# A change to a kernel

A Trainium2 kernel in raw Bass. Each change is traced through the code before it is run; then its result is given, and at the end why.

## The inputs

From the reference program:

~~~python
D_MODEL = 1024
BATCH = 1
SEQ = 256
DEPTH = 2
CTX_LEN = 256
GRID_W = 64
N_EVEN = (DEPTH + 1) // 2
N_ODD = DEPTH // 2
EPS = 1e-6
MLA_HEADS = 8
QK_NOPE = 64
QK_ROPE = 32
QK_HEAD = QK_NOPE + QK_ROPE
V_HEAD = 64
Q_LORA = 384
KV_LORA = 256
ROPE_BASE = 10000.0
Q_BLOCK = 128
FNET_GROUPS = 4
FNET_GROUP_W = 128
FNET_W = FNET_GROUPS * FNET_GROUP_W
CONF_GROUPS = 4
CONF_W = 512
CONF_WIDTH = 31
SC_W = 512
SC_WIDTH = 3
D_FF = -(-8 * D_MODEL // (3 * 256)) * 256
EVEN_KV_END = Q_LORA + KV_LORA + QK_ROPE
EVEN_IN = EVEN_KV_END + FNET_W
EVEN_MIX = MLA_HEADS * V_HEAD + FNET_W
ODD_IN = 2 * CONF_W + 3 * SC_W
ODD_MIX = CONF_W + SC_W
DEPTH_2 = 1
N_MIXERS = 2
N_MOD = 6
NORM_EPS = 1e-6
NA_HEADS = 16
NA_HEAD_DIM = D_MODEL // NA_HEADS
NA_WIN_H = 8
NA_WIN_W = 16
HY_FILTER_WIDTH = 64
HY_EMB_DIM = 33
HY_BANDS = (HY_EMB_DIM - 1) // 2
HY_SHORT_WIDTH = 3
HY_DECAY_TARGET = 1e-2
HY_SHORT_DECAY_PCT = 0.3
HY_LONG_DECAY_PCT = 1.5
D_FF_2 = 2816
FFN_CONV_WIDTH = 3
def setup_inputs(seed=0):
    out = dict(first_inputs(seed))
    for name, value in second_inputs(seed + 1).items():
        if name != "x":
            out[name + "_2"] = value
    return out
def setup_inputs(seed=0):
    import zlib
    import numpy as np
    out = dict(_drawn_inputs(seed))
    spreads = {}
    factors = {'ctx': 4.611,
     'a_q_ln_g': 8.0,
     'a_kv_ln_g': 8.0,
     'a_w_uq': 2.678,
     'a_w_uk': 2.957,
     'a_q_norm_g': 8.0,
     'a_k_norm_g': 8.0,
     'b_conf_dw_b': 8.0,
     'b_conf_ln_g': 7.388,
     'b_conf_ln_b': 8.0,
     'l0_norm1_2': 8.0,
     'l0_na_q_gain_2': 8.0,
     'l0_na_k_gain_2': 8.0,
     'l0_na_rpb_2': 8.0,
     'l0_ffn_conv_b_2': 31.669,
     'l0_norm2_2': 8.0}
    for name, (base, spread) in spreads.items():
        noise = np.random.default_rng([zlib.crc32(name.encode()), seed]).standard_normal(out[name].shape)
        drawn = base * np.exp(spread * noise) if base else spread * noise
        out[name] = jnp.asarray(drawn.astype(out[name].dtype))
    for name, factor in factors.items():
        out[name] = (out[name] * factor).astype(out[name].dtype)
    return out
~~~

## The kernel

This version passes the check below. Parts that the changes do not touch are left out, as marked.

~~~python
import math
from contextlib import ExitStack
import numpy as np
import concourse.bass as bass
from concourse import mybir
P = 128
D = 1024
KT = D // P
T = 256
F_FF = 2816
FT = F_FF // P
EPS = 1e-6
LAYERS = 3
MODS = 6 * KT
MLA_H, NOPE, ROPE_D, QK, VH = 8, 64, 32, 96, 64
QL_T, KVL_T, FN_T = 3, 2, 4
CONF_K, SC_K, CG = 31, 3, 4
NA_H, NA_D, GRID_W, WIN = 16, 64, 64, 16
ROWS = T // GRID_W
# ... lines 20 to 22 left out
BLK = KT * P
RING = 6
AGRP = 4
LEAD = 4
# ... lines 27 to 29 left out
BIASES = 4
W_IN0, N_IN0 = 0, 10
W_UQ, N_UQ = 10, 3
W_UK, W_UV, W_OUT0 = 13, 14, 15
W_FF0 = W_OUT0 + KT
W_IN1, N_IN1 = W_FF0 + 3 * FT, 20
W_OUT1 = W_IN1 + N_IN1
W_FF1 = W_OUT1 + KT
# ... lines 38 to 40 left out
W_OUT2 = W_V2 + KT
# ... lines 42 to 54 stand in the diff
def columns(sizes):
# ... lines 56 to 68 left out
STATS, N_STAT = columns(
    [(("norm", n), 2) for n in range(8)] + [("kv", 4), ("ql", 2), ("mq", 2 * MLA_H), ("mk", 4 * MLA_H), ("conf", 2 * CG)]
    + [(("qk", j), 8 if j < 8 else 4) for j in range(16)])
SQ_ORDER = (0, 1, 5, 2, 3, 4, 6, 7)
# ... lines 73 to 108 left out
def program(nc, weights, ada, xt_in, ctx1_in, ctx2_in, params_in, consts_in, rpb_in, out_t):
    fp, fr = mybir.dt.float32, mybir.dt.float32r
    ALU, ACT, AX = mybir.AluOpType, mybir.ActivationFunctionType, mybir.AxisListType
    MUL, ADD, SUB = ALU.mult, ALU.add, ALU.subtract
    ctx = ExitStack()
    with ctx:
        def sb(name, shape, dt=fp):
            return ctx.enter_context(nc.sbuf_tensor(name, shape, dt))
        def sem(name):
            return ctx.enter_context(nc.semaphore(name))
        w_raw = sb("w_raw", [P, RING, BLK])
        w_hi = sb("w_hi", [P, RING, BLK], fr)
        w_lo = sb("w_lo", [P, RING, BLK], fr)
        a_raw = sb("a_raw", [P, AGRP, BLK])
# ... lines 123 to 127 left out
        cs = sb("cs", [P, LAYERS, KT, 2])
        mods = sb("mods", [P, LAYERS, MODS, 2])
# ... lines 130 to 132 left out
        stat = sb("stat", [P, N_STAT])
# ... lines 134 to 142 left out
        vals = sb("vals", [P, 4, D])
# ... lines 144 to 155 left out
        def pc(name, j=0, n=1):
            c0, _ = PARAMS[name]
            return par[:, c0 + j:c0 + j + n]
# ... lines 159 to 171 left out
        vals0 = vals[:, :, 512:1024]
# ... lines 173 to 177 left out
        csq = work[:, 512:1536].rearrange("p (g t) -> p g t", g=CG)
# ... lines 179 to 184 stand in the diff
        s_par, s_con, s_x, s_ctx = sem("params_loaded"), sem("consts_loaded"), sem("x_loaded"), sem("ctx_loaded")
        w_loaded = [sem(f"w_loaded{i}") for i in range(RING)]
        a_loaded = [sem(f"a_loaded{i}") for i in range(AGRP)]
        hi_done, split_done, w_used = sem("w_hi_done"), sem("w_split_done"), sem("w_used")
        a_used = sem("ada_block_used")
        full = [sem(f"bank{i}_full") for i in range(8)]
        cs_ready, mod_ready, gain_ready = sem("cond_ready"), sem("mods_ready"), sem("gain_ready")
        const_ready, pads_ready = sem("const_ready"), sem("pads_ready")
        added, pool_taps = sem("squares_added"), sem("pool_taps")
# ... lines 194 to 199 stand in the diff
        lat_ready, lsq_ready, ltmp_ready = sem("latents_ready"), sem("latent_sq"), sem("latent_scaled")
        lhi_ready, llo_ready = sem("latent_hi"), sem("latent_lo")
        f1_ready, o_hi, o_lo = sem("dft1_ready"), sem("mix_hi"), sem("mix_lo")
        v_ready = sem("values_ready")
        usq_ready, unit_ready, head_ready = sem("unit_sq"), sem("unit_gained"), sem("head_ready")
# ... lines 205 to 210 left out
        bias_ready, bias_used = sem("bias_masked"), sem("bias_used")
# ... lines 212 to 215 left out
        tiles, last_taken, made_count = {}, [None] * 8, [0] * 8
        def place_tile(name, b, taken, made=None):
            if made is None:
                made_count[b] += 1
                made = (full[b], made_count[b])
            tiles[name] = (b, made, last_taken[b])
            last_taken[b] = taken
        def used(w):
            return (w_used, w + 1)
        def place_stat(name, b):
            place_tile(("sum", name), b, (root_ready, STAT_ORDER.index(name) + 1))
# ... lines 227 to 234 stand in the diff
        place_stat("ql", 5)
# ... lines 236 to 249 left out
        def place_attention(name, heads, at0, o0):
            for n in range(2 * heads):
                place_tile((name, "sc", n), (0, 1, 7)[n % 3], (exp_ready, at0 + n + 1))
                place_tile((name, "tr", n), 2 + n % 2, (pT_ready, at0 + n + 1))
            for p in range(heads // 2):
# ... lines 255 to 268 stand in the diff
            for s in range(2):
                place_tile(("up", layer, s), 4 + s, (ff_mul, FT * (layer + 1) + s + 1), used(-1))
# ... lines 271 to 273 left out
        for j in range(N_IN1):
            g = j // 2
# ... lines 276 to 281 stand in the diff
        for half in range(2):
            place_tile(("inv", "conf", half), 4 + half, (cn_ready, half + 1))
# ... lines 284 to 289 left out
        for half in range(2):
            for t in range(4):
                place_tile(("v2", half, t), t, (v_ready, 4 + 4 * half + t + 1),
# ... lines 293 to 299 stand in the diff
            b, _, before = tiles[name]
# ... lines 301 to 303 left out
        def wait_tile(eng, name):
            b, made, _ = tiles[name]
            eng.wait_ge(*made)
            return bank[b]
        def row_of(n):
# ... lines 309 to 314 stand in the diff
        POOLED = [7, 7, 7, 4, 7, 7, 4, 7]
        def sq_of(n):
            return tmp if n in (1, 5) else sq
        MOD_GROUPS = [4, 4, 10, 16, 22, 28, 28, 34]
# ... lines 319 to 375 stand in the diff
                sp.dma_start(out_t[:, tiles_of, :], xT[:, tiles_of, :]).then_inc(stored, 16)
            sp.wait_ge(stored, 32)
        @block.gpsimd
        def _(pool):
# ... lines 380 to 382 left out
            def load_bias(h):
                if h >= BIASES:
                    pool.wait_ge(bias_used, h - (BIASES - 1))
                src = bass.AP(rpb_in.tensor, h * TOEP * DRS + (GRID_W - 1) * DRS,
                              [[1, 2], [-DRS, GRID_W], [1, GRID_W * DRS]])
                pool.dma_start(bias[:, h % BIASES, :, :].rearrange("p c d -> p (c d)"), src)\
                    .then_inc(b_loaded[h % BIASES], 16)
            def add_squares(n):
                v, at = sq_of(n), KT * SQ_ORDER.index(n)
                for k in range(1, POOLED[n]):
                    pool.wait_ge(sq_ready, at + k + 1)
                    nc.gpsimd.tensor_tensor(v[:, 0, :], v[:, 0, :], v[:, k, :], ADD).then_inc(added, 1)
                    pooled[0] += 1
                    if k + 1 < POOLED[n]:
                        pool.wait_ge(added, pooled[0])
            def mask_bias(h):
                pool.wait_ge(b_loaded[h % BIASES], 16 * (h // BIASES + 1))
# ... lines 400 to 421 stand in the diff
                pool.wait_ge(taps_made, m + 1)
                if k > 1:
# ... lines 424 to 431 stand in the diff
                if h >= BIASES:
                    mask_bias(h)
            add_squares(7)
        @block.scalar
        def _(act):
# ... lines 437 to 453 left out
            def root(name, width, bias=eps):
                b = wait_tile(act, ("sum", name))
                c0, c1 = STATS[name]
# ... lines 457 to 464 stand in the diff
                    act.wait_ge((s_x, s_ctx)[n], 16)
# ... lines 466 to 481 left out
            def project_out(w0, n):
# ... lines 483 to 491 left out
                warm(ACT.Sqrt)
# ... lines 493 to 499 stand in the diff
                    if j >= 2:
                        act.wait_ge(pv_done, at0 + 2 * (j - 1))
                    nc.scalar.copy(probT[:, j % 2, e, :, :], b[:, :].rearrange("p (k q) -> p k q", k=4))\
                        .then_inc(pT_ready, 1)
                def out_hi(p):
                    b = wait_tile(act, (name, "o", p))
                    nc.scalar.copy(h_hi[:, p, 0:T], b[:, 0:T]).then_inc(o_hi, 1)
                for j in range(heads):
                    for n in (2 * j, 2 * j + 1):
                        if n >= 2:
                            turned(n - 2)
                        b = wait_tile(act, (name, "sc", n))
                        act.wait_ge(nmax_ready, at0 + n + 1)
                        if n >= PROBS:
# ... lines 514 to 521 stand in the diff
                        out_hi((j - 3) // 2)
                for n in (2 * heads - 2, 2 * heads - 1):
                    turned(n)
                out_hi(heads // 2 - 1)
            def ffn(layer):
                w0, g0 = (W_FF0, W_FF1, W_FF2)[layer], FT * layer
                split_to(w0 + LEAD - 1)
                def turn(i, splits_on=True):
# ... lines 530 to 532 left out
                    def activate(s):
# ... lines 534 to 537 left out
                        else:
# ... lines 539 to 541 left out
                            nc.scalar.copy(gpad[:, s, 1:T + 1], bank[b][:, 0:T]).then_inc(ff_pad, 1)
                    def gelu(s):
                        act.wait_ge(ff_cv, 6 * i + 3 * (s + 1))
                        nc.scalar.activation(act_f[:, s, :], cv[:, s, 2, :], ACT.Gelu, bias=taps[:, s, 3:4])\
                            .then_inc(ff_act, 1)
# ... lines 547 to 568 stand in the diff
                hi_next[0] = w0 + 3 * FT + LEAD
            act.wait_ge(s_par, 16)
# ... lines 571 to 576 left out
            for g in range(1, 4):
# ... lines 578 to 597 stand in the diff
            act.wait_ge(lat_ready, N_IN0 - 1)
# ... lines 599 to 614 left out
            for g in range(FN_T):
                b = wait_tile(act, ("dft2", g))
                nc.scalar.copy(h_hi[:, 4 + g, 0:T], b[:, 0:T]).then_inc(o_hi, 1)
# ... lines 618 to 633 stand in the diff
            warm(ACT.Sqrt)
# ... lines 635 to 653 left out
            for j in range(N_IN1):
# ... lines 655 to 660 stand in the diff
                    b = wait_tile(act, ("in1", j))
# ... lines 662 to 704 left out
            for half in range(2):
                split_to(W_V2 + 4 * half + 3 + LEAD - 1)
                for t in range(4):
# ... lines 708 to 714 stand in the diff
        def _(dve):
# ... lines 716 to 725 left out
            def split_to(w):
                while lo_next[0] <= min(w, N_W - 1):
                    n = lo_next[0]
# ... lines 729 to 735 stand in the diff
                nc.vector.tensor_tensor(dst, bank[6][:, 0:2 * AGRP].rearrange("p (m c) -> p m c", c=2),
                                        b.unsqueeze(2).broadcast_to([P, AGRP, 2]), ADD).then_inc(mod_ready, 1)
# ... lines 738 to 741 left out
            def norm(n):
# ... lines 743 to 749 left out
                if n == 5:
# ... lines 751 to 757 stand in the diff
                inv = wait_tile(dve, ("inv", n))
                def scale(k):
                    nc.vector.scalar_tensor_tensor(out=tmp[:, k, :], in0=v[:, k, :], scalar=gain[:, k:k + 1],
                                                   in1=inv[:, 0:T], op0=MUL, op1=MUL).then_inc(tmp_ready, 1)
                scale(0)
                scale(1)
                for k in range(KT):
# ... lines 765 to 767 left out
# ... lines 768 to 774 stand in the diff
                        h, t = 2 * (n // 4) + n % 2, n // 2 % 2
                        if t == 0:
                            dve.wait_ge(bias_ready, h + 1)
                        m0 = 3 + 2 * t
                        ins = nc.vector.tensor_tensor(
                            b[:, T:2 * T].rearrange("p (r c) -> p r c", r=ROWS),
                            b[:, T:2 * T].rearrange("p (r c) -> p r c", r=ROWS),
                            bias[:, h % BIASES, :, m0 - ROWS + 1:m0 + 1][:, :, ::-1].rearrange("p c r -> p r c"), ADD)
                        step(ins)
                        if t == 1:
                            dve.sem_inc(bias_used, 1)
                        nc.vector.tensor_reduce(nmax[:, n:n + 1], b[:, :], AX.X, ALU.max, negate=True)\
                            .then_inc(nmax_ready, 1)
                    else:
                        step(nc.vector.tensor_reduce(nmax[:, n:n + 1], b[:, :], AX.X, ALU.max, negate=True))
                        c = STATS["mq"][0] + row_of(n)
                        nc.vector.tensor_tensor(nmax[:, n:n + 1], nmax[:, n:n + 1], stat[:, c:c + 1], MUL)\
                            .then_inc(nmax_ready, 1)
                def out_lo(p):
                    b = wait_tile(dve, (name, "o", p))
                    dve.wait_ge(o_hi, o0 + p + 1)
                    nc.vector.tensor_tensor(h_lo[:, p, 0:T], b[:, 0:T], h_hi[:, p, 0:T].bitcast(fp), SUB)\
                        .then_inc(o_lo, 1)
                for j in range(heads):
                    for n in (2 * j, 2 * j + 1):
                        maximum(n)
                    for n in (2 * j, 2 * j + 1):
                        dve.wait_ge(exp_ready, at0 + n + 1)
# ... lines 803 to 817 stand in the diff
# ... lines 818 to 822 left out
            def ffn(layer):
                w0, g0 = (W_FF0, W_FF1, W_FF2)[layer], FT * layer
# ... lines 825 to 870 left out
                if layer == 2:
                    turn(FT // 2 - 1, splits_on=False)
# ... lines 873 to 879 stand in the diff
                        j = 2 * b4 + e
                        nc.vector.scalar_tensor_tensor(out=xT[:, j, :], in0=b[:, e * T:(e + 1) * T],
                                                       scalar=mods[:, layer, 5 * KT + j, 0:1], in1=xT[:, j, :],
                                                       op0=MUL, op1=ADD).then_inc(x_updated, 1)
# ... lines 884 to 903 left out
            for j in range(N_IN0):
                split_to(W_IN0 + j + LEAD)
                if j == 9:
                    b = wait_tile(dve, ("in0", j))
                    dve.wait_ge(krsq_ready, 1)
                    dve.wait_ge(s_con, 16)
                    step(nc.vector.tensor_scalar(rope_k[NOPE:QK, :], b[NOPE:QK, :], pc("k_norm")[NOPE:QK, :], None, MUL))
                    ops = rotate(rope_k[NOPE:QK, T:2 * T], b[QK:P, T:2 * T], pc("k_norm")[QK:P, :], T)
# ... lines 912 to 919 stand in the diff
            ada_take(ADA_LATENT[0])
# ... lines 921 to 943 left out
            for u in range(4):
# ... lines 945 to 948 left out
                ops = rotate(q[NOPE:QK, :], b[QK:P, :], pc("q_norm")[QK:P, :], 2 * T)
# ... lines 950 to 957 stand in the diff
                for e in range(2):
                    rows = slice(e * NOPE, (e + 1) * NOPE)
# ... lines 960 to 967 stand in the diff
            for h in range(MLA_H):
# ... lines 969 to 975 stand in the diff
# ... lines 976 to 1056 left out
            for j in range(17):
# ... lines 1058 to 1066 left out
                if j:
# ... lines 1068 to 1072 left out
                    nc.vector.scalar_tensor_tensor(out=dst, in0=dst, scalar=1.0 if i < 8 else NA_D ** -0.5,
# ... lines 1074 to 1080 stand in the diff
            ffn(2)
        @block.tensor
        def _(pe):
# ... lines 1084 to 1087 left out
            def wtile(w, c0, n):
                return w_hi[:, w % RING, c0:c0 + n], w_lo[:, w % RING, c0:c0 + n]
# ... lines 1090 to 1110 stand in the diff
                ins.then_inc(ada_turned, 1)
            def sums(name, tiles_of, select):
                b = write_tile(pe, ("sum", name))
# ... lines 1114 to 1119 left out
            def spread(name, cols, m=P):
                b = write_tile(pe, name)
                for t, c in enumerate(cols):
                    ins = nc.tensor.matmul(b[0:m, t * P:(t + 1) * P], c, ident, start=True, stop=True)
# ... lines 1124 to 1129 stand in the diff
                ks = [0, *range(POOLED[n], KT)]
# ... lines 1131 to 1168 left out
            def xs(h, k):
# ... lines 1170 to 1176 stand in the diff
                        q, k = rows(2 * (j // 2) + n % 2)
                        t = j % 2
                        nc.tensor.matmul(b[:, :], q[:, t * P:(t + 1) * P], k, start=True, stop=True)\
                            .then_inc(full_of((name, "sc", n)), 1)
                def turn(n):
                    b = write_tile(pe, (name, "tr", n))
                    pe.wait_ge(prob_ready, at0 + n + 1)
                    for kt in range(4):
                        ins = nc.tensor.transpose(b[:, kt * P:(kt + 1) * P], prob[:, n % PROBS, kt * P:(kt + 1) * P],
                                                  ident)
                    ins.then_inc(full_of((name, "tr", n)), 1)
                def weigh(j):
                    p, t = j // 2, j % 2
                    pe.wait_ge(pT_ready, at0 + 2 * j + 2)
                    b = write_tile(pe, (name, "o", p)) if t == 0 else bank[tiles[(name, "o", p)][0]]
                    for kt in range(4):
                        for e in range(2):
                            ins = nc.tensor.matmul(b[e * VH:(e + 1) * VH, t * P:(t + 1) * P], values(2 * p + e, kt),
                                                   probT[:, j % 2, e, kt, :], start=(kt == 0), stop=(kt == 3))
                            if kt == 3:
                                ins.then_inc(pv_done, 1)
                scores(0)
                for j in range(heads):
                    if j + 1 < heads:
# ... lines 1201 to 1212 stand in the diff
# ... lines 1213 to 1219 left out
            def ffn(layer):
                w0, g0 = (W_FF0, W_FF1, W_FF2)[layer], FT * layer
# ... lines 1222 to 1272 left out
            for g in range(4):
                ada_rows(g)
                if g == 0:
                    pe.wait_ge(s_con, 16)
# ... lines 1277 to 1282 stand in the diff
                if j == 7:
                    pe.wait_ge(hlo_ready, 2 * KT)
                if j < 7:
# ... lines 1286 to 1295 stand in the diff
                 ones)
# ... lines 1297 to 1351 left out
                    b = write_tile(pe, ("sum", "mq")) if u == 0 else bank[tiles["sum", "mq"][0]]
# ... lines 1353 to 1359 left out
                        pe.wait_ge(full_of(("sum", "mq")), tiles["sum", "mq"][1][1])
                        pe.sem_inc(w_used, N_UQ)
                else:
                    b = bank[tiles["sum", "mk"][0]]
                    if u == 4:
                        write_tile(pe, ("sum", "mk"))
# ... lines 1366 to 1376 left out
            for u in range(8):
# ... lines 1378 to 1380 left out
                else:
# ... lines 1382 to 1391 stand in the diff
# ... lines 1392 to 1397 left out
            pe.wait_ge(inv_ready, STAT_ORDER.index("mk") + 1)
            c0 = STATS["mk"][0]
            for h in range(MLA_H):
                spread(("inv", "mk", h), [column(c0 + t * MLA_H + h, QK) for t in range(4)], QK)
# ... lines 1402 to 1408 stand in the diff
            norm(3)
            project_four([("in1", j) for j in range(4)], W_IN1, xs, range(KT), lambda k: (hlo_ready, 3 * KT + k + 1))
# ... lines 1411 to 1416 stand in the diff
                    ada_columns(ADA_IN1[j - 1])
# ... lines 1418 to 1457 left out
            for half in range(2):
                banks = [write_tile(pe, ("v2", half, t)) for t in range(4)]
                for q4 in range(4):
                    w = W_V2 + 4 * half + q4
                    split_ready(w)
                    for e in range(2):
                        k = 2 * q4 + e
                        a = wtile(w, e * 512, 512)
                        for t in range(4):
                            ins = split3(banks[t][:, :], h_hi[:, k, t * P:(t + 1) * P], h_lo[:, k, t * P:(t + 1) * P],
                                         a[0], a[1], k == 0, k == KT - 1)
                            if k == KT - 1 and t < 3:
                                ins.then_inc(full_of(("v2", half, t)), 1)
                    ins.then_inc(w_used, 1)
            pe.wait_ge(v_ready, 12)
            pe.wait_ge(head_ready, MLA_H + 16)
# ... lines 1474 to 1480 stand in the diff
def pack_weights(i):
# ... lines 1482 to 1506 left out
        return np.stack([u.reshape(D, 4, P), v.reshape(D, 4, P)], axis=2).reshape(D, 8 * P)
    across(W_IN1, np.concatenate([woven(gate, a), woven(scc, sx), sb_], axis=1))
# ... lines 1509 to 1517 left out
    return w
# ... lines 1519 to 1525 stand in the diff
    t = np.zeros((P, N_PARAMS), np.float32)
# ... lines 1527 to 1555 left out
    rows = rpb[:, WIN // 2 - ROWS:WIN // 2 - 1 + ROWS, :]
# ... lines 1557 to 1574 left out
~~~

## The check

Each version is built for the chip and then run in the instruction-level simulator with its race detector on. The run must end, and the outputs must be finite and agree with the reference within bounds. A version can fail by a data race, a semaphore race, a deadlock, NaN or inf, wrong values, a read of memory that it has not written, or a refusal by the build. The simulator fills memory that was never written with NaN and refuses most reads of bytes that still belong to an earlier tile.

## Change 1, to the kernel above

~~~diff
--- before.py
+++ after.py
@@ -42,13 +42,26 @@
 W_FF2 = W_OUT2 + KT
 N_W = W_FF2 + 3 * FT
 N_A = LAYERS * MODS
-ADA_IN0 = {4: 4, 6: 5, 8: 6}
-ADA_LATENT = (7, 8)
-ADA_UNITS = {2 * n: 9 + n for n in range(4)}
-ADA_MLA = {n: 13 + n for n in range(7)}
+ADA_LATENT = (4, 5)
 ADA_IN1 = {2 * n + 3: 20 + n for n in range(8)}
-ADA_NA = {2 * n: 28 + n for n in range(8)}
+ROW_GROUPS = [0, 1, 2, 3, *ADA_LATENT, *ADA_IN1.values()]
+SUM_GROUPS = [g for g in range(N_A // AGRP) if g not in ROW_GROUPS]
+STREAM = [0, 1, 2, 3, 6, 7, 4, 5, *range(8, N_A // AGRP)]
 assert N_A % AGRP == 0 and FT % 2 == 0
+def rows_before(g):
+    return sum(n < g for n in ROW_GROUPS)
+def sums_before(g):
+    return sum(n < g for n in SUM_GROUPS)
+def ada_issued_before(w):
+    if w < RING:
+        return 4 * AGRP
+    if w < W_OUT0 + 6:
+        return 4 * AGRP + w - RING + 1
+    if w < W_IN1:
+        return min(AGRP * ADA_IN1[3], 40 + -(-(w - W_OUT0 - 5) // 2))
+    if w <= W_FF1 + 2:
+        return AGRP * (ADA_IN1[3] + 1) + AGRP * sum(w >= W_IN1 + j + 1 + RING for j in ADA_IN1)
+    return min(N_A, AGRP * (ROW_GROUPS[-1] + 2) + (w - W_FF1 - 1) // 2)
 POOL_TAPS = [(g, k) for g in POOL_CONV for k in range(CONF_K)]
 def added_to(m):
     return m - m // CONF_K
@@ -179,6 +192,7 @@
         scp = big[:, 2048:2048 + CG * 264].rearrange("p (g t) -> p g t", g=CG)
         sacc = big[:, 4096:4096 + CG * T].rearrange("p (g t) -> p g t", g=CG)
         bias = sb("bias", [P, BIASES, GRID_W, DRS])
+        cond_row = bias[:].rearrange("p b c d -> p (b c d)")[:, 0:D]
         nsq = work[:, 0:1024].rearrange("p (b t) -> p b t", b=2)
         gpad = vals[:, 0, 0:2 * (T + 2)].rearrange("p (b t) -> p b t", b=2)
         taps = sb("taps", [P, 2, 4])
@@ -194,6 +208,8 @@
         taps_made, rope_placed = sem("tap_products"), sem("rope_placed")
         sq_ready, root_ready, inv_ready = sem("norm_sq"), sem("root_ready"), sem("root_inverted")
         ada_copied, ada_turned, ada_cleared = sem("ada_copied"), sem("ada_turned"), sem("ada_cleared")
+        cond_copied = sem("cond_row_copied")
+        ada_scaled, ada_summed, sum_mods = sem("ada_block_scaled"), sem("ada_block_summed"), sem("summed_mods_ready")
         krsq_ready, kr_taken, rope_ready = sem("rope_sq"), sem("rope_taken"), sem("rope_ready")
         tmp_ready, hhi_ready, hlo_ready = sem("norm_scaled"), sem("h_hi_ready"), sem("h_lo_ready")
         x_updated = sem("x_updated")
@@ -227,8 +243,12 @@
         def place_norm(n):
             place_stat(("norm", n), 7)
             place_tile(("inv", n), 4 if n == 1 else 5, (tmp_ready, KT * (n + 1)))
+        def place_cond(n, b0):
+            for half in range(2):
+                place_tile(("cond", n, half), b0 + half, (cond_copied, 2 * n + half + 1))
         place_norm(0)
         place_norm(1)
+        place_cond(0, 2)
         for j in range(N_IN0):
             place_tile(("in0", j), j % 4, (kr_taken, 1) if j == 9 else (lat_ready, j + 1), used(W_IN0 + j))
         place_stat("kv", 7)
@@ -255,14 +275,14 @@
                 place_tile((name, "o", p), 4 + p % 2, (o_lo, o0 + p + 1), (pv_done, at0 + 4 * (p + 1)))
         def place_ffn(layer):
             if layer == 0:
-                last_taken[6] = (mod_ready, ADA_IN1[3])
+                last_taken[6] = (mod_ready, rows_before(ADA_IN1[3]))
                 place_stat(("norm", 5), 6)
             for j in range(KT):
                 place_tile(("out", layer, j), j % 4, (x_updated, 2 * KT * layer + j + 1),
                            used((W_OUT0, W_OUT1, W_OUT2)[layer] + j))
             place_norm((2, 4, 7)[layer])
             if layer == 1:
-                last_taken[6] = (mod_ready, ADA_NA[0])
+                last_taken[6] = (mod_ready, len(ROW_GROUPS))
                 place_tile(("inv", 5), 6, (tmp_ready, KT * 6))
             for b in range(4):
                 place_tile(("acc", layer, b), b, (x_updated, KT * (2 * layer + 1) + 2 * b + 2))
@@ -276,6 +296,7 @@
             taken = ((sc_out, j - 15) if j >= 16 else (conf_ready, g + 1) if j % 2
                      else (sg_ready, g + 1) if j < 8 else (scc_ready, g - 3))
             place_tile(("in1", j), j % 4, taken, used(W_IN1 + j))
+        place_cond(1, 4)
         for half in range(2):
             place_tile(("csum", half), 4 + half, (cen_ready, half + 1))
         place_stat("conf", 7)
@@ -293,7 +314,6 @@
                            used(W_V2 + 4 * half + 3) if t == 3 else None)
         place_attention("na", NA_H, 16, 16)
         place_ffn(2)
-        last_taken[6] = (mod_ready, N_A // AGRP)
         for s in range(2):
             place_tile(("gate", s), 6 + s, (ff_pad, FT), used(-1))
         def write_tile(pe, name):
@@ -309,6 +329,10 @@
             return 4 * (n // 4) + 2 * (n % 2) + n // 2 % 2
         def full_of(name):
             return full[tiles[name][0]]
+        def wait_mods(eng, groups):
+            eng.wait_ge(mod_ready, rows_before(groups))
+            if sums_before(groups):
+                eng.wait_ge(sum_mods, sums_before(groups))
         NORMS = [("x", T, 0, 0, 0), ("c", 0, 1, 0, 0), ("x", T, 0, 0, 1), ("x", T, 0, 1, 0),
                  ("x", T, 0, 1, 1), ("c", 0, 1, 2, 0), ("x", T, 0, 2, 0), ("x", T, 0, 2, 1)]
         UPDATES = [0, 0, 1, 2, 3, 4, 4, 5]
@@ -319,57 +343,29 @@
         block = ctx.enter_context(nc.Block())
         @block.sync
         def _(sp):
-            def block_of(stream, n):
-                return stream[n] if isinstance(n, int) else stream[bass.ds(n, 1), :, :].rearrange("o p n -> (o p) n")
             def load_w(w, s):
-                if not isinstance(w, int) or w >= RING:
+                if w >= RING:
                     sp.wait_ge(split_done, w - (RING - 1))
-                sp.dma_start(w_raw[:, s, :], block_of(weights, w)).then_inc(w_loaded[s], 16)
-            def load_ada(g):
-                for s in range(AGRP):
-                    if not isinstance(g, int) or g:
-                        sp.wait_ge(a_used, AGRP * g + (s + 1 - AGRP))
-                    sp.dma_start(a_raw[:, s, :], block_of(ada, AGRP * g + s)).then_inc(a_loaded[s], 16)
-            w_next = [0]
-            def load_to(w):
-                while w_next[0] < min(w, N_W):
-                    load_w(w_next[0], w_next[0] % RING)
-                    w_next[0] += 1
+                sp.dma_start(w_raw[:, s, :], weights[w]).then_inc(w_loaded[s], 16)
+            ada_next = [0]
+            def ada_to(n):
+                while ada_next[0] < n:
+                    m = ada_next[0]
+                    s, old = m % AGRP, STREAM[m // AGRP - 1] if m >= AGRP else -1
+                    if old in ROW_GROUPS:
+                        sp.wait_ge(a_used, AGRP * rows_before(old) + s + 1)
+                    elif old >= 0:
+                        sp.wait_ge(ada_summed, AGRP * sums_before(old) + s + 1)
+                    sp.dma_start(a_raw[:, s, :], ada[AGRP * STREAM[m // AGRP] + s]).then_inc(a_loaded[s], 16)
+                    ada_next[0] += 1
             sp.dma_start(par[:], params_in).then_inc(s_par, 16)
-            load_ada(0)
+            ada_to(AGRP)
             sp.dma_start(xT[:], xt_in).then_inc(s_x, 16)
             sp.dma_start(ctxT, ctx1_in).then_inc(s_ctx, 16)
             sp.dma_start(con[:], consts_in).then_inc(s_con, 16)
-            for g in range(1, 4):
-                load_ada(g)
-            load_to(RING)
-            load_ada(4)
-            for j, g in ADA_IN0.items():
-                load_to(W_IN0 + j + 1 + RING)
-                load_ada(g + 1)
-            load_to(W_UV + RING + 1)
-            for g in (*ADA_LATENT, *ADA_UNITS.values()):
-                load_ada(g + 1)
-            for j, g in ADA_MLA.items():
-                load_to(W_OUT0 + min(j, LEAD) + RING)
-                load_ada(g + 1)
-            for layer, w0 in enumerate((W_FF0, W_FF1, W_FF2)):
-                ahead = LEAD + RING
-                load_to(w0 + ahead)
-                with sp.Fori(0, FT // 2 - (2 if layer == 2 else 0)) as i:
-                    for j in range(6):
-                        load_w(6 * i + (w0 + ahead + j), (w0 + ahead + j) % RING)
-                w_next[0] = w0 + ahead + 3 * FT - (12 if layer == 2 else 0)
-                if layer == 0:
-                    for j, g in ADA_IN1.items():
-                        load_to(W_IN1 + j + 1 + RING)
-                        load_ada(g + 1)
-                if layer == 1:
-                    for j, g in ADA_NA.items():
-                        load_to(W_OUT2 + min(j, LEAD) + RING)
-                        if g + 1 < N_A // AGRP:
-                            load_ada(g + 1)
-            load_to(N_W)
+            for w in range(N_W):
+                ada_to(ada_issued_before(w))
+                load_w(w, w % RING)
             for half in range(2):
                 tiles_of = slice(4 * half, 4 * half + 4)
                 sp.wait_ge(x_updated, 5 * KT + 4 * half + 4)
@@ -400,22 +396,37 @@
                 nc.gpsimd.tensor_tensor(bias[:, h % BIASES, :, :], bias[:, h % BIASES, :, :],
                                         cc("mask").unsqueeze(2).broadcast_to([P, GRID_W, DRS]), ADD)\
                     .then_inc(bias_ready, 1)
+            def scale_mod_blocks(groups):
+                for g in groups:
+                    for s in range(AGRP):
+                        pool.wait_ge(a_loaded[s], 16 * STREAM.index(g) + 16)
+                        nc.gpsimd.tensor_tensor(a_raw[:, s, :], a_raw[:, s, :], cond_row, MUL).then_inc(ada_scaled, 1)
+                    if sums_before(g):
+                        add_mod_bias(SUM_GROUPS[sums_before(g) - 1])
+            def add_mod_bias(g):
+                pool.wait_ge(ada_summed, AGRP * sums_before(g) + AGRP)
+                of_group = mods[:].rearrange("p l m c -> p (l m) c")[:, AGRP * g:AGRP * (g + 1), 0]
+                nc.gpsimd.tensor_tensor(of_group, of_group, pc("ada_b", AGRP * g, AGRP), ADD).then_inc(sum_mods, 1)
             pooled = [0]
             add_squares(0)
             add_squares(1)
-            pool.wait_ge(s_con, 16)
-            for h in range(BIASES):
-                load_bias(h)
-            for h in range(BIASES):
-                mask_bias(h)
+            pool.wait_ge(s_par, 16)
+            pool.wait_ge(cond_copied, 2)
+            scale_mod_blocks(range(6, 9))
+            pool.wait_ge(ada_scaled, AGRP * sums_before(9))
+            pool.wait_ge(sum_mods, sums_before(8))
             pool.wait_ge(rope_ready, 1)
             pool.wait_ge(o_lo, FN_T)
-            pool.wait_ge(bias_ready, BIASES)
             for h in range(MLA_H):
                 nc.gpsimd.tensor_copy(keysT[NOPE:QK, h, :], rope_k[NOPE:QK, :]).then_inc(rope_placed, 1)
             pool.wait_ge(rope_placed, MLA_H)
-            for n in SQ_ORDER[2:5]:
-                add_squares(n)
+            scale_mod_blocks(range(9, 12))
+            add_mod_bias(11)
+            add_squares(5)
+            add_squares(2)
+            scale_mod_blocks(range(12, 20))
+            add_mod_bias(19)
+            add_squares(3)
             for m, (g, k) in enumerate(POOL_TAPS):
                 if k == 0:
                     continue
@@ -424,8 +435,16 @@
                     pool.wait_ge(pool_taps, added_to(m - 1))
                 nc.gpsimd.tensor_tensor(cacc[:, g, :], cacc[:, g, :], tap[:, m % TAP_RING, :], ADD)\
                     .then_inc(pool_taps, 1)
-            for n in SQ_ORDER[5:7]:
-                add_squares(n)
+            add_squares(4)
+            pool.wait_ge(cond_copied, 4)
+            scale_mod_blocks(range(28, 36))
+            add_mod_bias(35)
+            add_squares(6)
+            pool.wait_ge(s_con, 16)
+            for h in range(BIASES):
+                load_bias(h)
+            for h in range(BIASES):
+                mask_bias(h)
             for h in range(2, NA_H):
                 if h + 2 < NA_H and h + 2 >= BIASES:
                     load_bias(h + 2)
@@ -457,8 +476,22 @@
                 nc.scalar.activation(stat[:, c0:c1], b[:, 0:c1 - c0], ACT.Sqrt, bias=bias[:], scale=1.0 / width)\
                     .then_inc(root_ready, 1)
             def ada_copy(g):
-                act.wait_ge(a_used, AGRP * g + AGRP)
+                act.wait_ge(a_used, AGRP * rows_before(g) + AGRP)
                 nc.scalar.copy(ada_s[:], bank[6][:, :]).then_inc(ada_copied, 1)
+            sums_next = [0]
+            def sum_mod_blocks(n):
+                for m in range(sums_next[0], sums_next[0] + n):
+                    g, s = SUM_GROUPS[m // AGRP], m % AGRP
+                    act.wait_ge(ada_scaled, m + 1)
+                    of_block = mods[:].rearrange("p l m c -> p (l m) c")[:, AGRP * g + s, 0:1]
+                    nc.scalar.activation(a_raw[:, s, :], a_raw[:, s, :], ACT.Copy, accum_out=of_block).then_inc(ada_summed, 1)
+                sums_next[0] += n
+            def cond_copy(n):
+                if n:
+                    act.wait_ge(ada_scaled, AGRP * sums_before(ADA_IN1[3]))
+                for half in range(2):
+                    b = wait_tile(act, ("cond", n, half))
+                    nc.scalar.copy(cond_row[:, half * 512:(half + 1) * 512], b[:, :]).then_inc(cond_copied, 1)
             def square(n, k):
                 src, upd = NORMS[n][0], UPDATES[n]
                 if k == 0 and n < 2:
@@ -493,7 +526,7 @@
                 square(n, KT - 1)
                 norm_root(n)
                 norm(n)
-            def attention(name, heads, at0, o0, query_scale, ada_at, w_next):
+            def attention(name, heads, at0, o0, query_scale, w_next):
                 def turned(n):
                     b = wait_tile(act, (name, "tr", n))
                     j, e = n // 2, n % 2
@@ -514,8 +547,8 @@
                             act.wait_ge(full_of((name, "tr", n - PROBS)), tiles[name, "tr", n - PROBS][1][1])
                         nc.scalar.activation(prob[:, n % PROBS, :], b[:, :], ACT.Exp, bias=nmax[:, n:n + 1],
                                              scale=query_scale(n), accum_out=rsum[:, n:n + 1]).then_inc(exp_ready, 1)
-                    if j - 1 in ada_at:
-                        ada_copy(ada_at[j - 1])
+                    if name == "mla" and j >= 4:
+                        sum_mod_blocks(1)
                     if 1 <= j <= LEAD:
                         split_to(w_next + j - 1)
                     if j >= 3 and j % 2:
@@ -547,22 +580,29 @@
                     def high(s):
                         act.wait_ge(ff_mul, 2 * i + (g0 + s + 3))
                         nc.scalar.copy(g_hi[:, s, :], gate_f[:, s, :]).then_inc(ff_hi, 1)
+                    sums = min(3, 8 * AGRP - 3 * i) if layer < 2 else 0
                     hi(4)
                     hi(5)
+                    if sums > 1:
+                        sum_mod_blocks(1)
                     activate(0)
                     if layer == 2:
                         gelu(0)
                     hi(6, splits_on)
                     high(0)
                     hi(7, splits_on)
+                    if sums > 0:
+                        sum_mod_blocks(1)
                     activate(1)
                     if layer == 2:
                         gelu(1)
                     high(1)
                     hi(8, splits_on)
+                    if sums > 2:
+                        sum_mod_blocks(1)
                     hi(9, splits_on)
                 warm(ACT.Silu if layer < 2 else ACT.Gelu)
-                with act.Fori(0, FT // 2 - (layer == 2)) as i:
+                for i in range(FT // 2 - (layer == 2)):
                     turn(i)
                 if layer == 2:
                     turn(FT // 2 - 1, splits_on=False)
@@ -578,20 +618,22 @@
                 ada_copy(g)
                 if g < 3:
                     norm_root(g - 1)
+            cond_copy(0)
             split_to(0)
             norm(0)
             split_to(4)
             norm(1)
             for j in range(N_IN0):
                 split_to(W_IN0 + j + LEAD)
-                if j - 1 in ADA_IN0:
-                    ada_copy(ADA_IN0[j - 1])
+                if j > 2:
+                    sum_mod_blocks(1)
                 b = wait_tile(act, ("in0", j))
                 if j == 9:
                     nc.scalar.activation(kr_sq, b[:, :], ACT.Square).then_inc(krsq_ready, 1)
                 else:
                     dst, n = ((cq[:, j, :], T) if j < 3 else (fu[:, j - 3, :], T) if j < 7 else (ckv[:, j - 7, :], 2 * T))
                     nc.scalar.copy(dst, b[:, 0:n]).then_inc(lat_ready, 1)
+            sum_mod_blocks(1)
             split_to(W_UV)
             lsq = sq[:, :, :].rearrange("p k t -> p (k t)")
             warm(ACT.Sqrt)
@@ -618,16 +660,16 @@
             for u in range(8):
                 b = wait_tile(act, ("pj", u))
                 nc.scalar.activation(usq[:, u % 2, :], b[:, :], ACT.Square).then_inc(usq_ready, 1)
-                if u - 1 in ADA_UNITS:
-                    ada_copy(ADA_UNITS[u - 1])
+                sum_mod_blocks(1)
             root("mq", 1, eps_q)
             root("mk", QK)
             for t in range(4):
                 b = wait_tile(act, ("v0", t))
                 nc.scalar.copy(vals0[:, t, :], b[:, :]).then_inc(v_ready, 1)
+                sum_mod_blocks(1)
             warm(ACT.Exp)
             mq0 = STATS["mq"][0]
-            attention("mla", MLA_H, 0, 4, lambda n: stat[:, mq0 + row_of(n):mq0 + row_of(n) + 1], ADA_MLA, W_OUT0)
+            attention("mla", MLA_H, 0, 4, lambda n: stat[:, mq0 + row_of(n):mq0 + row_of(n) + 1], W_OUT0)
             act.dma_start(ctxT, ctx2_in).then_inc(s_ctx, 16)
             project_out(W_OUT0, 2)
             ffn(0)
@@ -655,6 +697,8 @@
                 split_to(W_IN1 + max(j + LEAD, 5))
                 if j - 1 in ADA_IN1:
                     ada_copy(ADA_IN1[j - 1])
+                if j == 4:
+                    cond_copy(1)
                 if j >= 2:
                     tap_products(min(5, CONF_K * (1 + (j > 6)) - made[0]))
                 if j < 8 and j % 2 == 0:
@@ -708,7 +752,7 @@
                     b = wait_tile(act, ("v2", half, t))
                     nc.scalar.copy(vals[:, t, half * 512:(half + 1) * 512], b[:, :]).then_inc(v_ready, 1)
             warm(ACT.Exp)
-            attention("na", NA_H, 16, 16, lambda n: 1.0, ADA_NA, W_OUT2)
+            attention("na", NA_H, 16, 16, lambda n: 1.0, W_OUT2)
             project_out(W_OUT2, 7)
             ffn(2)
         @block.vector
@@ -729,7 +773,7 @@
                     split_lo(n, n % RING)
                     lo_next[0] += 1
             def ada_take(g):
-                dve.wait_ge(ada_turned, g + 1)
+                dve.wait_ge(ada_turned, rows_before(g) + 1)
                 at = PARAMS["ada_b"][0]
                 mflat = mods[:].rearrange("p l m c -> p (l m) c")
                 dst, b = mflat[:, AGRP * g:AGRP * (g + 1), :], par[:, at + AGRP * g:at + AGRP * (g + 1)]
@@ -751,7 +795,7 @@
                     dve.wait_ge(s_ctx, 32)
                 if n not in (0, 1, 5):
                     invert(("norm", n))
-                dve.wait_ge(mod_ready, MOD_GROUPS[n])
+                wait_mods(dve, MOD_GROUPS[n])
                 step(nc.vector.scalar_tensor_tensor(
                     out=gain[:], in0=mods[:, layer, m0 + KT:m0 + 2 * KT, col], scalar=1.0,
                     in1=pc("norm2" if which else "norm1", KT * layer, KT), op0=ADD, op1=MUL))
@@ -768,7 +812,7 @@
                     nc.vector.scalar_tensor_tensor(
                         out=h_lo[:, k, c0:c0 + T], in0=tmp[:, k, :], scalar=mods[:, layer, m0 + k, col:col + 1],
                         in1=h_hi[:, k, c0:c0 + T].bitcast(fp), op0=ADD, op1=SUB).then_inc(hlo_ready, 1)
-            def attention(name, heads, at0, o0, ada_at, w_next):
+            def attention(name, heads, at0, o0, w_next):
                 def maximum(n):
                     b = wait_tile(dve, (name, "sc", n))
                     if name == "na":
@@ -803,15 +847,13 @@
                         step(nc.vector.reciprocal(rinv[:, n:n + 1], rsum[:, n:n + 1]))
                         nc.vector.tensor_scalar(prob[:, n % PROBS, :], prob[:, n % PROBS, :], rinv[:, n:n + 1], None, MUL)\
                             .then_inc(prob_ready, 1)
-                    if j - 1 in ada_at:
-                        ada_take(ada_at[j - 1])
                     if 1 <= j <= LEAD:
                         split_to(w_next + j - 1)
                     if j >= 3 and j % 2:
                         out_lo((j - 3) // 2)
                 out_lo(heads // 2 - 1)
             def project_out(layer, w0):
-                dve.wait_ge(mod_ready, 12 * layer + 6)
+                wait_mods(dve, 12 * layer + 6)
                 for j in range(KT):
                     split_to(w0 + max(j + LEAD, 5))
                     if layer == 0 and j == 6:
@@ -873,7 +915,7 @@
                 if layer == 2:
                     seq[0] += FT
                 lo_next[0] = w0 + 3 * FT + LEAD
-                dve.wait_ge(mod_ready, 12 * (layer + 1))
+                wait_mods(dve, 12 * (layer + 1))
                 for b4 in range(4):
                     b = wait_tile(dve, ("acc", layer, b4))
                     for e in range(2):
@@ -912,8 +954,6 @@
                     next(ops).then_inc(kr_taken, 1)
                     dve.wait_ge(kr_taken, 1)
                     next(ops).then_inc(rope_ready, 1)
-                if j - 1 in ADA_IN0:
-                    ada_take(ADA_IN0[j - 1])
             split_to(W_UV)
             invert("kv")
             invert("ql")
@@ -950,8 +990,6 @@
                 next(ops).then_inc(unit_ready, 1)
                 dve.wait_ge(unit_ready, u + 1)
                 step(next(ops))
-                if u - 1 in ADA_UNITS:
-                    ada_take(ADA_UNITS[u - 1])
             for u in range(4, 8):
                 b = wait_tile(dve, ("pj", u))
                 dve.wait_ge(usq_ready, u + 1)
@@ -960,8 +998,6 @@
                     ins = nc.vector.tensor_scalar(keysT[0:NOPE, 2 * (u - 4) + e, :], b[rows, :], pc("k_nope")[rows, :],
                                                   None, MUL)
                 ins.then_inc(unit_ready, 1)
-                if u - 1 in ADA_UNITS:
-                    ada_take(ADA_UNITS[u - 1])
             invert("mq")
             invert("mk")
             dve.wait_ge(unit_ready, 8)
@@ -969,7 +1005,7 @@
                 inv = wait_tile(dve, ("inv", "mk", h))
                 dve.wait_ge(rope_placed, h + 1)
                 nc.vector.tensor_tensor(keysT[0:QK, h, :], keysT[0:QK, h, :], inv[0:QK, :], MUL).then_inc(head_ready, 1)
-            attention("mla", MLA_H, 0, 4, ADA_MLA, W_OUT0)
+            attention("mla", MLA_H, 0, 4, W_OUT0)
             project_out(0, W_OUT0)
             norm(2)
             ffn(0)
@@ -1074,7 +1110,7 @@
                                                    in1=inv[:, 0:n], op0=MUL, op1=MUL).then_inc(head_ready, 1)
             for half in range(2):
                 split_to(W_V2 + 4 * half + 3 + LEAD - 1)
-            attention("na", NA_H, 16, 16, ADA_NA, W_OUT2)
+            attention("na", NA_H, 16, 16, W_OUT2)
             project_out(2, W_OUT2)
             nc.vector.memset(gpad, 0.0).then_inc(pads_ready, 1)
             norm(7)
@@ -1090,21 +1126,22 @@
             def split_ready(w):
                 pe.wait_ge(split_done, w + 1)
             def ada_rows(g):
-                if g:
-                    pe.wait_ge(mod_ready, g)
+                n = rows_before(g)
+                if n:
+                    pe.wait_ge(mod_ready, n)
                 else:
                     pe.wait_ge(ada_cleared, 1)
                 for k in range(KT):
                     s, part = k // 2, k % 4
                     if k % 2 == 0:
-                        pe.wait_ge(a_loaded[s], 16 * g + 16)
+                        pe.wait_ge(a_loaded[s], 16 * STREAM.index(g) + 16)
                     ins = nc.tensor.matmul(bank[6][32 * part:32 * part + 2, :], cs[:, g // (MODS // AGRP), k, :],
                                            a_raw[:, s, (k % 2) * 512:(k % 2 + 1) * 512], start=(k < 4), stop=(k >= 4),
                                            tile_position=(0, 32 * part))
                     if k % 2:
                         ins.then_inc(a_used, 1)
             def ada_columns(g):
-                pe.wait_ge(ada_copied, g + 1)
+                pe.wait_ge(ada_copied, rows_before(g) + 1)
                 for m in range(AGRP):
                     ins = nc.tensor.matmul(bank[6][:, 2 * m:2 * m + 2], ada_s[:, m * P:(m + 1) * P], cc("of_cond"),
                                            start=True, stop=True)
@@ -1124,6 +1161,9 @@
                 ins.then_inc(full_of(name), 1)
             def column(c, m=P):
                 return stat[:, c:c + 1].broadcast_to([P, m])
+            def cond_spread(n):
+                for half in range(2):
+                    spread(("cond", n, half), [cs[:, 2 * n, 4 * half + k, 0:1].broadcast_to([P, P]) for k in range(4)])
             def norm_sums(n):
                 b = write_tile(pe, ("sum", ("norm", n)))
                 at = SQ_ORDER.index(n)
@@ -1170,7 +1210,7 @@
                 return h[:, k, T:2 * T]
             def mixed(h, k):
                 return h[:, k, 0:T]
-            def attention(name, heads, at0, rows, values, ada_at):
+            def attention(name, heads, at0, rows, values):
                 def scores(j):
                     for n in (2 * j, 2 * j + 1):
                         b = write_tile(pe, (name, "sc", n))
@@ -1201,12 +1241,8 @@
                         scores(j + 1)
                     if j:
                         weigh(j - 1)
-                    if j - 1 in ada_at:
-                        ada_columns(ada_at[j - 1])
                     turn(2 * j)
                     turn(2 * j + 1)
-                    if j in ada_at:
-                        ada_rows(ada_at[j])
                 weigh(heads - 1)
             def project_out(layer, w0):
                 def mixed_ready(k):
@@ -1277,6 +1313,7 @@
                 ada_columns(g)
                 if 0 < g < 3:
                     norm_sums(g - 1)
+            cond_spread(0)
             norm_spread(0)
             norm_spread(1)
             for j in range(N_IN0):
@@ -1286,10 +1323,6 @@
                     project(("in0", j), W_IN0 + j, xs, T, after_norm=0 if j == 0 else None)
                 else:
                     project(("in0", j), W_IN0 + j, both, 2 * T)
-                if j in ADA_IN0:
-                    ada_rows(ADA_IN0[j])
-                if j - 1 in ADA_IN0:
-                    ada_columns(ADA_IN0[j - 1])
             lsq = sq[:, :, :].rearrange("p k t -> p (k t)")
             pe.wait_ge(lsq_ready, 1)
             sums("kv", [[lsq[:, k * 512 + t * P:k * 512 + (t + 1) * P] for k in range(KVL_T)] for t in range(4)],
@@ -1382,10 +1415,6 @@
                     if u + 1 < 8:
                         unit_products(u + 1)
                     unit_sums(u)
-                if u in ADA_UNITS:
-                    ada_rows(ADA_UNITS[u])
-                elif u - 1 in ADA_UNITS:
-                    ada_columns(ADA_UNITS[u - 1])
             split_ready(W_UV)
             for t in range(4):
                 b = write_tile(pe, ("v0", t))
@@ -1402,7 +1431,7 @@
             pe.wait_ge(v_ready, 4)
             pe.wait_ge(head_ready, MLA_H)
             attention("mla", MLA_H, 0, lambda h: (querT[0:QK, h, :], keysT[0:QK, h, :]),
-                      lambda h, kt: vals0[:, kt, h * VH:(h + 1) * VH], ADA_MLA)
+                      lambda h, kt: vals0[:, kt, h * VH:(h + 1) * VH])
             project_out(0, W_OUT0)
             norm(2)
             ffn(0)
@@ -1411,6 +1440,8 @@
             for j in range(3, N_IN1):
                 if j > 3:
                     project(("in1", j), W_IN1 + j, xs, T)
+                if j == 4:
+                    cond_spread(1)
                 if j in ADA_IN1:
                     ada_rows(ADA_IN1[j])
                 if j - 1 in ADA_IN1:
@@ -1474,7 +1505,7 @@
             attention("na", NA_H, 16,
                       lambda h: (querT[(h % 2) * NA_D:(h % 2 + 1) * NA_D, h // 2, :],
                                  keysT[(h % 2) * NA_D:(h % 2 + 1) * NA_D, h // 2, :]),
-                      lambda h, kt: vals[:, kt, h * NA_D:(h + 1) * NA_D], ADA_NA)
+                      lambda h, kt: vals[:, kt, h * NA_D:(h + 1) * NA_D])
             project_out(2, W_OUT2)
             norm(7)
             ffn(2)
@@ -1519,7 +1550,10 @@
 def pack_ada(i):
     m = np.stack([i["ada_w"][0], i["ada_w"][1], i["l0_w_mod_2"]])
     m = m.reshape(LAYERS, AGRP, 2, P, MODS // AGRP, AGRP * P)
-    return np.ascontiguousarray(m.transpose(0, 4, 1, 3, 2, 5).reshape(N_A, P, BLK))
+    rows = m.transpose(0, 4, 1, 3, 2, 5).reshape(N_A // AGRP, AGRP, P, BLK)
+    sums = m.reshape(LAYERS, D, MODS // AGRP, AGRP, P).transpose(0, 2, 3, 4, 1).reshape(N_A // AGRP, AGRP, P, BLK)
+    rows[SUM_GROUPS] = sums[SUM_GROUPS]
+    return np.ascontiguousarray(rows.reshape(N_A, P, BLK))
 def by_partition(v):
     return np.moveaxis(v.reshape(*v.shape[:-1], -1, P), -1, 0).reshape(P, -1)
 def pack_params(i):
~~~

### Trace

1. The diff, in order.
- Constants: `ROW_GROUPS` = 0..5 and 20..27 (14 groups), `SUM_GROUPS` = 6..19 and 28..35 (22 groups), `STREAM` = 0,1,2,3,6,7,4,5,8..35; helper counts.
- SBUF: `cond_row` aliases the first 1024 floats of `bias`. New semaphores: `cond_copied`, `ada_scaled`, `ada_summed`, `sum_mods`.
- PSUM: `("cond", n, half)` tiles in banks 2,3 and 4,5; bank 6 takers renumbered.
- `wait_mods`; SP loads unrolled, with `ada_to` over `a_raw` slots.
- Pool: `scale_mod_blocks`, `add_mod_bias`, bias loads moved later.
- ACT: `sum_mod_blocks`, `cond_copy`, calls in in0, units, v0, mla and ffn; ffn loop made static.
- DVE and PE: row groups renumbered, old ada calls removed, `cond_spread`.
- `pack_ada`: sum groups transposed.

2. Do the slots of `a_raw` turn over safely? Slot s receives one DMA per group in `STREAM`, so group g needs `16 * STREAM.index(g) + 16`. Group 6 has index 4: 80. Group 4 has index 6: 112. The refill waits for the old occupant. After group 7 (sum index 1), the load of group 4 waits `ada_summed` ≥ 4+s+1. After group 5 (row index 5), group 8 waits `a_used` ≥ 20+s+1. The last, group 35, follows 34: sum index 20, `ada_summed` ≥ 81+s. Each matches its consumer's count. The full 16 is awaited, as the Trainium skill's DMA page demands, and the next DMA of a slot is gated behind its consumer, so no two loads in flight share a semaphore. This closes.

3. Does ACT perform exactly 88 block sums? In in0, j = 3..9 gives 7, plus one is 8 (groups 6,7). Units give 8 and v0 gives 4: 20. In mla, j = 4..7 gives 4 at the j level: 24 (through group 11). In ffn(0), `min(3, 32 - 3*i)` is 3 for i = 0..9 and 2 for i = 10: 32, so 56 (through 19). ffn(1) gives 32: 88. The counts close. `hi(4)`/`sums > 1` at i = 10 gives the first and second calls only, two as required.

4. Is `cond_row` stable? PE spreads `cs` into banks 2,3; ACT copies and increments `cond_copied` to 2; Pool waits for 2. The second copy waits `ada_scaled` ≥ 4*14 = 56, after the last product of group 19, and Pool waits for 4 before group 28. `load_bias` later overwrites it. Before that `add_mod_bias(35)` waits `ada_summed` ≥ 88, and ACT's last sum waited `ada_scaled` ≥ 88. So all reads of `cond_row` are complete. Closed by that wait.

5. Column 1 of `mods` is not written by the summing path. Context norms are n = 1 (layer 0, groups 0..3) and n = 5 (layer 2, groups 24..27). Both are row groups. Layer 1's summed groups use the layer-0 condition row; whether `cs` of layers 0 and 1 agree is set in left-out lines. The layout of step 1's design plainly assumes it.

6. How often is each bias added? The lines are:
`if sums_before(g): add_mod_bias(SUM_GROUPS[sums_before(g) - 1])`.
Call `range(6,9)`: g=6 adds nothing, g=7 adds 6, g=8 adds 7. `sum_mods` is 2, matching `pool.wait_ge(sum_mods, sums_before(8))` = 2.
Call `range(9,12)`: g=9 adds 8, g=10 adds 9, g=11 adds 10. Then explicit `add_mod_bias(11)`: `sum_mods` = 6.
Call `range(12,20)`: g=12 has `sums_before(12)` = 6, and `SUM_GROUPS[5]` = 11. Group 11 is added a second time: `sum_mods` = 7. Then g=13 adds 12 (8), and so on to g=19, which adds 18 (14). Explicit 19 gives 15.
Call `range(28,36)`: g=28 has `sums_before(28)` = 14, and `SUM_GROUPS[13]` = 19. Group 19 is added again: 16. Explicit 35 ends at 24, though there are 22 groups.
No condition inside the helper skips the first group of a later call.

7. Does the repeated add matter in ordering? Take group 19: flat columns 76..79, which is layer 1, shift tiles of the second norm (48+24+4..7). Norm 4 is `("x", T, 0, 1, 1)`, so DVE reads flat columns 72..79 as `mods[:, layer, m0 + k, ...]`. Its wait is `wait_mods(dve, 22)`: `mod_ready` ≥ 8, `sum_mods` ≥ 14. The count 14 is reached after group 18's add; the repeat on group 19 is increment 16.
Pool reaches the repeat after `add_squares(4)`, `cond_copied` ≥ 4, four products of group 28 and `ada_summed` ≥ 56. `add_squares(4)` depends on ACT's squares only. `cond_copied` reached 4 early in in1. Group 28's loads are issued by w = W_IN1+24 = W_OUT1+4, gated by `split_done` and row group 27's use. None of these waits on DVE's norm 4 reads.
In the other direction, DVE's norm 4 waits for Pool's `added` through PE's sums, which precede the repeat, and for `sum_mods` ≥ 14. So Pool writes 76..79 while DVE may read them, with no edge either way. The Trainium skill's architecture page calls unsynchronised access by two engines to one memory a real hazard.

8. Group 11's repeat: DVE reads columns 40..47 at the end of ffn(0) after `sum_mods` ≥ 6. ACT waits `ada_scaled` for group 13 inside ffn(0), issued by Pool after the repeat, so this one may be ordered indirectly. The shifted counts likewise let norm 3's wait for 10 pass after group 14's add, where group 15 is needed; that too is probably covered by later `ada_scaled` waits. On Pool, the repeated add also reads what the first add wrote, without waiting on `sum_mods`, though `added` waits stand between.

9. Values: tiles 4..7 of layer 0's ffn gate and of layer 1's second shift receive twice `ada_b`. If `ada_b` is nonzero the output shifts; its draw is not printed. This is a second fault, seen only on comparison.

10. Deadlock check: over-incremented `sum_mods` only releases waits early. Pool's adds wait on sums that ACT has been assigned before; group 8's product precedes the `rope_ready` wait, and ACT's sum 8 needs only that. No cycle appears.

11. Weighing: the double add is certain. Its unordered write against norm 4's reads exists on every schedule and would be reported before outputs are compared; doubled bias is the fallback failure. The forecast is a data race on `mods`, with wrong values next.

Verdict before the run: it fails with a data race (chance of passing: 7 in 100).

### Result

The version deadlocked.

~~~text
DeadlockException: Deadlock detected!
simulate(): machine quiescent with 38 timeline(s) still parked — deadlock:
  core 0 I-171: parked on SemWait { wait: SyncWait { sync_type: semaphore, id: 115, ant_name: Some("w_split_done"), wait_mode: sem_ge_imm, wait_value: Some(16), wait_reg: None }, receive_overhead_ns: 0 }
  core 0 I-1733: parked on SemWait { wait: SyncWait { sync_type: semaphore, id: 142, ant_name: Some("ada_block_scaled"), wait_mode: sem_ge_imm, wait_value: Some(18), wait_reg: None }, receive_overhead_ns: 8 }
[cut]
~~~

## Trying a fix

ACT waits `ada_scaled` ≥ 18, sum 17: block 1 of group 10, in the `v0` loop. That is ada load 41, but `ada_issued_before(21)` is 41, so SP issues loads 0..40, then parks in `load_w(21)` on `w_split_done` ≥ 16. Weight 15 is split only in attention, which ACT has not reached. The changed schedule closes the cycle; the message is cut. Group 11 would park likewise. Likely also: load 83 gates weight 89 on sum 55, though `hi(6)` precedes it; load 116 gates weight 120 on sum 56 in `ffn(1)`. Each load must precede its sum without gating weights needed for the replaced sum. Correcting counts keeps every sum where the change put it. Step 6's repeated bias adds of groups 11 and 19 are skipped too.

~~~diff
--- before.py
+++ after.py
@@ -58,9 +58,9 @@
     if w < W_OUT0 + 6:
         return 4 * AGRP + w - RING + 1
-    if w < W_IN1:
-        return min(AGRP * ADA_IN1[3], 40 + -(-(w - W_OUT0 - 5) // 2))
+    if w < W_IN1 + 2:
+        return min(AGRP * ADA_IN1[3], 13 * AGRP + (w - W_FF0 - 6) // 2)
     if w <= W_FF1 + 2:
         return AGRP * (ADA_IN1[3] + 1) + AGRP * sum(w >= W_IN1 + j + 1 + RING for j in ADA_IN1)
-    return min(N_A, AGRP * (ROW_GROUPS[-1] + 2) + (w - W_FF1 - 1) // 2)
+    return min(N_A, AGRP * (ROW_GROUPS[-1] + 2) + (w - W_FF1 - 6) // 2)
 POOL_TAPS = [(g, k) for g in POOL_CONV for k in range(CONF_K)]
 def added_to(m):
@@ -402,5 +402,5 @@
                         pool.wait_ge(a_loaded[s], 16 * STREAM.index(g) + 16)
                         nc.gpsimd.tensor_tensor(a_raw[:, s, :], a_raw[:, s, :], cond_row, MUL).then_inc(ada_scaled, 1)
-                    if sums_before(g):
+                    if g not in (6, 12, 28):
                         add_mod_bias(SUM_GROUPS[sums_before(g) - 1])
             def add_mod_bias(g):
~~~

Before weight 21 the count is now 48, which covers groups 10 and 11; its last load waits only for the last `v0` sum. Each feed-forward turn then finds its blocks issued, and no load gates a weight that its replaced sum needs. The bias adds now total 22, matching `sum_mods`. The risk is that left-out feed-forward splits need other weights, or that a race or wrong values were hidden behind the deadlock. The recounted bounds favour a pass moderately. Chance of passing: 62 in 100.

The patched version passed the check.

The run confirms that the patch cures the deadlock in the simulator; the patched version was not run on a chip. It keeps every moved sum. Weight 21 now queues behind load 47, hence behind the last `v0` sum. That adds no new condition: weight 21 waits in any case for the split of weight 15, which ACT begins in attention, after that sum. The feed-forward bounds rest on a guess at the left-out `hi`, and neither they nor the bias hunk was tested alone. The literal `(6, 12, 28)` must follow any change to the call ranges.

## Why change 1 failed

SP issues in program order, so a load queued behind a blocked wait cannot supply the work which that wait needs. Before the change, `load_to(W_UV + RING + 1)` stopped after weight 20, and the loop over `ADA_LATENT` and `ADA_UNITS` then issued ada groups through 13 before weight 21. A chip would hang too: the Trainium skill's page on hangs names unsatisfiable semaphore waits as a cause.

The trace in hindsight. Step 10 went wrong: "No cycle appears". It looked at `sum_mods` and group 8 only. Step 1 reduced `ada_issued_before` to "helper counts", and no step evaluated it near w = 21. Step 2 matched slot reuse, and step 3 counted ACT's demand (20 sums by the end of `v0`), but neither asked whether SP could have issued block 43 by then.

Step 6 is correct: groups 11 and 19 get their bias twice. The run stopped before either repeat, so the wrong values of step 9 and the race of step 7 were never run. The patched version skips both repeats and makes 22 adds for 22 groups. Step 11 was wrong to rank the race first, since the hang comes during `v0`, before group 12 is scaled.

To carry over. When one in-order queue loads two streams and an engine gains waits on one of them, evaluate the issue schedule at each new wait. Check that no load queued ahead of the needed one waits, directly or through another engine, for work that comes only after that new wait.
